# A change to a kernel

A Trainium2 kernel in Tile for eight cores. Each change is traced through the code before it is run; then its result is given, and at the end why.

## The inputs

From the reference program:

~~~python
D_MODEL = 1024
BATCH = 1
SEQ = 1024
DEPTH = 1
DEC_BATCH = 1
DEC_SEQ = 2048
PAST_LEN = 128
FOURIER_GROUPS = 4
FOURIER_GROUP_DIM = 128
FOURIER_WIDTH = FOURIER_GROUPS * FOURIER_GROUP_DIM
N_HEADS = 8
N_KV_HEADS = 2
HEAD_DIM = 64
ATTN_WIDTH = N_HEADS * HEAD_DIM
KV_WIDTH = N_KV_HEADS * HEAD_DIM
WINDOW = 128
BLOCK = 128
N_BUCKETS = 32
MAX_DISTANCE = 128
MIX_WIDTH = FOURIER_WIDTH + ATTN_WIDTH
IN_WIDTH = FOURIER_WIDTH + ATTN_WIDTH + 2 * KV_WIDTH
N_EXPERTS = 16
CAPACITY_FACTOR = 2
D_EXPERT = 1024
EPS = 1e-6
kernel_name = "hybrid_fnet_swa_ec_encoder"
_drawn_inputs = setup_float32
def setup_float32(seed: int = 0) -> dict:
    key = jax.random.key(0)
    ks = jax.random.split(key, 16)
    f32 = jnp.float32
    nrm = lambda k, shape, scale: jax.random.normal(k, shape, f32) * scale
    return {
        "x_prompt": nrm(ks[0], (BATCH, SEQ, D_MODEL), 1.0),
        "x_sample": nrm(ks[1], (DEC_BATCH, DEC_SEQ, D_MODEL), 1.0),
        "w_in": nrm(ks[2], (DEPTH, D_MODEL, IN_WIDTH), D_MODEL ** -0.5),
        "w_fourier": nrm(ks[3], (DEPTH, FOURIER_GROUPS, FOURIER_GROUP_DIM, FOURIER_GROUP_DIM), FOURIER_GROUP_DIM ** -0.5),
        "attn_sink": nrm(ks[4], (DEPTH, N_HEADS), 0.5),
        "rel_bias": nrm(ks[5], (N_BUCKETS, N_HEADS), 0.1),
        "w_out": nrm(ks[6], (DEPTH, MIX_WIDTH, D_MODEL), MIX_WIDTH ** -0.5),
        "norm_mix": 1.0 + nrm(ks[7], (DEPTH, D_MODEL), 0.02),
        "norm_ffn": 1.0 + nrm(ks[8], (DEPTH, D_MODEL), 0.02),
        "w_router": nrm(ks[9], (DEPTH, D_MODEL, N_EXPERTS), D_MODEL ** -0.5),
        "w_gate": nrm(ks[10], (DEPTH, N_EXPERTS, D_MODEL, D_EXPERT), D_MODEL ** -0.5),
        "w_up": nrm(ks[11], (DEPTH, N_EXPERTS, D_MODEL, D_EXPERT), D_MODEL ** -0.5),
        "w_down": nrm(ks[12], (DEPTH, N_EXPERTS, D_EXPERT, D_MODEL), D_EXPERT ** -0.5),
        "norm_final": 1.0 + nrm(ks[13], (D_MODEL,), 0.02),
    }
def setup_float32(seed=0):
    import zlib
    import numpy as np
    out = dict(_drawn_inputs(seed))
    spreads = {}
    factors = {'attn_sink': 8.0,
     'rel_bias': 5.646,
     'norm_mix': 4.055,
     'norm_ffn': 3.86,
     'norm_final': 2.745}
    for name, (base, spread) in spreads.items():
        noise = np.random.default_rng([zlib.crc32(name.encode()), seed]).standard_normal(out[name].shape)
        drawn = base * np.exp(spread * noise) if base else spread * noise
        out[name] = __import__('jax').numpy.asarray(drawn.astype(out[name].dtype))
    for name, factor in factors.items():
        out[name] = (out[name] * factor).astype(out[name].dtype)
    return out
def setup_inputs():
    return {k: jnp.asarray(v).astype(jnp.bfloat16) for k, v in setup_float32(0).items()}
~~~

## The kernel

This version passes the check below. Parts that the changes do not touch are left out, as marked.

~~~python
import ml_dtypes
import numpy as np
import concourse.bass as bass
import concourse.libnrt as libnrt
from concourse import mybir
from concourse.libnrt import PhysicalAddress
from concourse.kernels.custom_comms.operand import get_peer_info
BF = mybir.dt.bfloat16
F16 = mybir.dt.float16
F32 = mybir.dt.float32
U32 = mybir.dt.uint32
AF = mybir.ActivationFunctionType
ALU = mybir.AluOpType
AX = mybir.AxisListType
EPS = 1e-6
NEG = -1e30
GROUPS = [list(range(8))]
KM = 15
NIT = 6
SLO = -127.0
SHI = 1.0
def input_shard_spec():
    e = (None, ("core_a", "core_b", "hbm"), None, None)
    return {"w_gate": e, "w_up": e, "w_down": e}
def t5_bucket(rel):
    ret = np.where(rel > 0, 16, 0)
    n = np.abs(rel)
    large = 8 + (np.log(np.maximum(n, 1).astype(np.float32) / np.float32(8)) / np.float32(np.log(16.0)) * np.float32(8)).astype(np.int32)
    large = np.minimum(large, 15)
    return ret + np.where(n < 8, n, large)
def make_consts():
# ... lines 32 to 49 left out
    same = (q[:, None] == q[None, :]) / np.sqrt(8)
# ... lines 51 to 55 left out
    same = (q8[:, None] == q8[None, :]) / 4.0
# ... lines 57 to 60 left out
    oh = np.zeros((33, 512), np.float32)
    oh[t5_bucket(rel), np.arange(512)] = 1
# ... lines 63 to 69 left out
    c["iota"] = np.tile(np.arange(256), (128, 1)).astype(np.float16)
# ... lines 71 to 93 left out
def kernel(tc, ins, outs):
    nc = tc.nc
    C = make_consts()
    K = {n: nc.inline_tensor(a, name="cst_" + n) for n, a in C.items()}
    pid = nc.partition_id()
    xp, xs = ins["x_prompt"][0], ins["x_sample"][0]
    Hd = [nc.dram_tensor("h_p", [1024, 1024], F16), nc.dram_tensor("h_s", [2048, 1024], F16)]
    Pd = [[nc.dram_tensor("p_p", [1024, 1024], BF)],
          [nc.dram_tensor("p_s0", [2048, 512], BF), nc.dram_tensor("p_s1", [2048, 512], BF)]]
    bd = nc.dram_tensor("bias_d", [8, 512], BF)
# ... lines 104 to 108 left out
    wg0 = ctx.enter_context(tc.sbuf_pool(name="wg0", bufs=1))
    psp = ctx.enter_context(tc.psum_pool(name="ps", bufs=8))
    def ps(shape, dt=F32):
        return psp.tile(shape, dt, tag="bank", name="bank")
    alt = [0]
    def evac(out, in_, eng=None):
        alt[0] += 1
        e = eng or ("v" if alt[0] % 2 else "s")
        if e == "v":
            return nc.vector.tensor_copy(out, in_)
        return nc.scalar.copy(out, in_)
    pacm = tc.sbuf_pool(name="ph1", bufs=1)
    pa = pacm.__enter__()
    def cload(pool, name, shape, dt, src=None, eng=None):
        t = pool.tile(shape, dt, name="c_" + name)
        (eng or nc.sync).dma_start(out=t[:], in_=K[name][:, :] if src is None else src)
        return t
    XC1 = pa.tile([128, 8, 512], BF, name="XCs")
    XS1 = pa.tile([128, 8, 256], BF, name="XSs")
    for _ in range(2):
        pa.tile([128, 8, 384], BF, name="SQ0", tag="SQ", bufs=2)
    for _ in range(2):
        pa.tile([128, 2, 4, 128], F16, name="UV0", tag="UV", bufs=2)
    TW = pa.tile([128, 3, 3, 128], F16, name="TW")
    CW = pa.tile([128, 4, 256], F16, name="CW")
    XS = [pa.tile([128, 8, 128], BF, name="XSp"), XS1]
    ZF = {1: pa.tile([128, 4, 256], F16, name="zfT1"), 0: pa.tile([128, 4, 128], F16, name="zfT0")}
    RBC = {"s1": pa.tile([128, 256], F32, name="rbs1"), "c1": pa.tile([128, 512], F32, name="rbc1"), "s0": pa.tile([128, 128], F32, name="rbs0")}
    Z = pa.tile([128, 512], BF, name="Z")
    WF = pa.tile([128, 4, 128], BF, name="WF")
    XC = [pa.tile([128, 8, 384], BF, name="XCp"), XC1]
    WI = pa.tile([128, 8, 1280], BF, name="WI")
    RBC["c0"] = pa.tile([128, 384], F32, name="rbc0")
    WG = WI[:].bitcast(F16)
    wi = ins["w_in"][0].rearrange("(k p) n -> p k n", p=128)
    def tload(dst, src):
        nc.sync.dma_start_transpose(out=dst, in_=src)
# ... lines 146 to 150 left out
    RB = pa.tile([33, 8], BF, name="RB")
# ... lines 152 to 154 left out
    gm = pa.tile([128, 8], BF, name="gm")
# ... lines 156 to 164 left out
    sink = cp.tile([128, 8], BF, name="sink")
# ... lines 166 to 170 left out
    WO = pb.tile([128, 8, 1024], BF, name="WO", tag="big")
    nc.sync.dma_start(out=WO[:], in_=ins["w_out"][0].rearrange("(k p) n -> p k n", p=128))
    XR = cp.tile([128, 3, 1024], BF, name="XR")
# ... lines 174 to 176 left out
    GF = cp.tile([128, 1024], BF, name="GF")
    nc.sync.dma_start(out=GF[:], in_=ins["norm_ffn"][:, :].to_broadcast([128, 1024]))
    WR = cp.tile([128, 8, 16], BF, name="WR")
# ... lines 180 to 182 left out
    iota = cload(cp, "iota", [128, 256], F16, eng=nc.sync)
    val = cload(cp, "val", [128, 2 * 24 * 4], F16, eng=nc.sync)
    scan = cload(cp, "scan", [128, 96], F32, eng=nc.sync)
    GL = cp.tile([128, 1024], BF, name="GL")
    nc.sync.dma_start(out=GL[:], in_=ins["norm_final"][:].unsqueeze(0).to_broadcast([128, 1024]))
    W = {}
    chain = []
    def bulk(out, in_):
        i = nc.sync.dma_start(out=out, in_=in_)
        if len(chain) >= 2:
            tc.add_manual_dep(i.ins, chain[-2].ins.name, mybir.DependencyInfo(mybir.DependencyClass.Sync, mybir.DependencyReason.DATA), reason="bulk loads in pairs")
        chain.append(i)
    def wload(pool, n, e):
        t = pool.tile([128, 8, 1024], BF, name=f"{n}{e}")
        src = ins["w_" + n][0, e].rearrange("(k p) n -> p k n", p=128)
        for c in range(0, 8, 2):
            bulk(t[:, c:c + 2, :], src[:, c:c + 2, :])
        W[n, e] = t
# ... lines 201 to 205 left out
    epst = cp.tile([128, 1], F32, name="epst")
    nc.vector.memset(epst[:], EPS)
    mhalf = cp.tile([128, 1], F32, name="mhalf")
    nc.vector.memset(mhalf[:], -0.5)
    onesb = pa.tile([128, 128], BF, name="onesb")
    nc.vector.memset(onesb[:], 1.0 / 1024)
    gmf = pa.tile([128, 8], F32, name="gmf")
    nc.vector.tensor_copy(gmf[:], gm[:])
    sinkf = cp.tile([128, 8], F32, name="sinkf")
# ... lines 215 to 217 left out
    bsb = pa.tile([8, 512], BF, name="bsb")
    nc.vector.tensor_copy(bsb[:], pt[:])
    nc.gpsimd.dma_start(out=bd[:, :], in_=bsb[:])
    B1 = pb.tile([128, 8, 384], BF, name="B1", tag="b1")
    src = bd[:, :]
    BQ = pa.tile([128, 8, 384], BF, name="BQ", tag="SQ", bufs=2)
    nc.gpsimd.dma_start(out=BQ[:], in_=bass.AP(tensor=src.tensor, offset=src.offset, ap=[[1, 128], [512, 8], [1, 384]]))
    RTC = {}
    def stats(nm, X, n, tok):
        pt = ps([128, n])
        nt = n // 128
        if tok:
            pt2 = ps([128, 2 * nt])
        for kh in range(2):
            SQ = pa.tile([128, 4, n], BF, name="SQ" + nm, tag="SQ", bufs=2)
            nc.vector.tensor_tensor(SQ[:, 0:2], X[:, 4 * kh:4 * kh + 2], X[:, 4 * kh:4 * kh + 2], ALU.mult)
            nc.scalar.activation(SQ[:, 2:4], X[:, 4 * kh + 2:4 * kh + 4], AF.Square)
            for k in range(4):
                nc.tensor.matmul(pt[:], lhsT=onesb[:], rhs=SQ[:, k, :], start=kh == 0 and k == 0, stop=kh == 1 and k == 3)
            if tok:
                for t in range(nt):
                    for k in range(4):
                        nc.tensor.matmul(pt2[:, kh * nt + t:kh * nt + t + 1], lhsT=SQ[:, k, t * 128:(t + 1) * 128], rhs=onesb[:, 0:1], start=k == 0, stop=k == 3)
        r = RBC[nm]
        nc.scalar.activation(r[:], pt[:], AF.Ln, bias=epst[:])
        nc.scalar.activation(r[:], r[:], AF.Exp, scale=-0.5)
        if tok:
            r = pa.tile([128, nt], F32, name="rt" + nm)
            nc.vector.tensor_copy(r[:], pt2[:, 0:nt])
            nc.vector.tensor_tensor(r[:], r[:], pt2[:, nt:2 * nt], ALU.add)
            nc.scalar.activation(r[:], r[:], AF.Ln, bias=epst[:])
            nc.scalar.activation(r[:], r[:], AF.Exp, scale=-0.5)
            RTC[nm] = r
    stats("s1", XS[1], 256, False)
    stats("c1", XC[1], 512, True)
    for k in range(8):
        if k % 4 == 3:
            nc.gpsimd.tensor_scalar(WG[:, k, :], WI[:, k, :], gmf[:, k:k + 1], 1.0, ALU.mult, ALU.mult)
        else:
            nc.vector.tensor_scalar(WG[:, k, :], WI[:, k, :], gmf[:, k:k + 1], None, ALU.mult)
    for s in range(2):
        pt = ps([128, 512])
# ... lines 260 to 265 left out
    Y = pb.tile([128, 3, 2, 512], F16, name="Y", tag="yy")
    def fourier(seq):
        n = 128 * (1 + seq)
        zfT = ZF[seq]
        for m in range(4):
            pt = ps([128, n])
            for k in range(8):
                nc.tensor.matmul(pt[:], lhsT=WG[:, k, m * 128:(m + 1) * 128], rhs=XS[seq][:, k, :], start=k == 0, stop=k == 7)
            nc.vector.tensor_tensor(zfT[:, m, :], pt[:], RBC[f"s{seq}"][:], ALU.mult)
        for t in range(seq, 1 + 2 * seq):
            l = t - seq
            UV = pa.tile([128, 2, 4, 128], F16, name="UV", tag="UV", bufs=2)
            for gh in range(2):
                pt = ps([128, 2, 2, 128])
                for g2 in range(2):
                    g = gh * 2 + g2
                    nc.tensor.matmul(pt[:, g2].rearrange("p a b -> p (a b)"), lhsT=zfT[:, g, l * 128:(l + 1) * 128], rhs=CW[:, g, :], start=True, stop=True)
                evac(UV[:, :, gh * 2:gh * 2 + 2, :], pt[:].rearrange("p g v d -> p v g d"))
            u = UV[:, 0].rearrange("p g d -> p (g d)")
            v = UV[:, 1].rearrange("p g d -> p (g d)")
            pr = ps([128, 512])
            nc.tensor.matmul(pr[:], lhsT=TW[:, t, 0], rhs=u, start=True, stop=False)
            nc.tensor.matmul(pr[:], lhsT=TW[:, t, 2], rhs=v, start=False, stop=True)
            pi = ps([128, 512])
            nc.tensor.matmul(pi[:], lhsT=TW[:, t, 0], rhs=v, start=True, stop=False)
            nc.tensor.matmul(pi[:], lhsT=TW[:, t, 1], rhs=u, start=False, stop=True)
            evac(Y[:, t, 0, :], pr[:])
            evac(Y[:, t, 1, :], pi[:])
    qT, kT, V = {}, {}, {}
    def qkv(seq):
        nq, nk = (128, 384) if seq == 0 else (256, 512)
        X, rb, rt = XC[seq], RBC[f"c{seq}"], RTC[f"c{seq}"]
        if seq == 0:
            QK = pb.tile([128, 1664], F16, name="QK", tag="g4", bufs=4)
            qT[0] = QK[:, 0:512].rearrange("p (m n) -> p m n", m=4)
            KV = QK[:, 512:1664].rearrange("p (m n) -> p m n", m=3)
        else:
            qT[seq] = pb.tile([128, 4, nq], F16, name=f"qT{seq}", tag="g4", bufs=4)
            KV = pb.tile([128, 3, nk], F16, name=f"KV{seq}", tag="g4", bufs=4)
        kT[seq] = (KV[:, 0, :], KV[:, 2, :])
        V[seq] = KV[:, 1, :].rearrange("p (t d) -> p t d", d=128)
        pt = ps([128, nk])
        for k in range(8):
            nc.tensor.matmul(pt[:], lhsT=WG[:, k, 1024:1152], rhs=X[:, k, :], start=k == 0, stop=k == 7)
        nc.vector.tensor_tensor(kT[seq][0], pt[:], rb[:], ALU.mult)
        nc.scalar.copy(KV[0:64, 2, :], KV[64:128, 0, :])
        nc.scalar.copy(KV[64:128, 2, :], KV[0:64, 0, :])
        yield
        for m in range(4):
            pt = ps([128, nq])
            for k in range(8):
                nc.tensor.matmul(pt[:], lhsT=WG[:, k, 512 + m * 128:640 + m * 128], rhs=X[:, k, 128:128 + nq], start=k == 0, stop=k == 7)
            nc.vector.scalar_tensor_tensor(qT[seq][:, m, :], pt[:], 0.125, rb[:, 128:128 + nq], ALU.mult, ALU.mult)
            yield
        for t in range(nk // 128):
            pt = ps([128, 128])
            for k in range(8):
                nc.tensor.matmul(pt[:], lhsT=X[:, k, t * 128:(t + 1) * 128], rhs=WG[:, k, 1152:1280], start=k == 0, stop=k == 7)
            nc.scalar.activation(V[seq][:, t, :], pt[:], AF.Copy, scale=rt[:, t:t + 1])
            yield
    A = [pb.tile([128, 1, 8, 64], F16, name="Ap"), pb.tile([128, 2, 8, 64], F16, name="As")]
    def attend(seq):
        heads = [(b, h) for b in range(1 + seq) for h in range(8)]
        st = {}
        blk = {}
        def score(i):
            b, h = heads[i]
            if h == 0:
                nm = cp.tile([128, 8], F32, name="nm", tag="nm", bufs=2)
                den = cp.tile([128, 8], F32, name="den", tag="den", bufs=2)
                blk[b] = (nm, den)
            nm, den = blk[b]
            m, par, s = h // 2, h % 2, h // 4
            rows = slice(64 * par, 64 * par + 64)
            ed = {(0, 0): [(0, 0), (1, 256)], (1, 0): [(2, 0)], (1, 1): [(3, 256)]}[seq, b]
            sp = ps([128, 384])
            nc.tensor.matmul(sp[:], lhsT=qT[seq][rows, m, b * 128:(b + 1) * 128], rhs=kT[seq][s ^ par][rows, b * 128:b * 128 + 384], start=True, stop=False)
            for j, (v, c) in enumerate(ed):
                nc.tensor.matmul(sp[:, c:c + 128], lhsT=ident[:], rhs=edge[:, v, :], start=False, stop=j == len(ed) - 1)
            tt = pb.tile([128, 384], F32, name="tt", tag="tt", bufs=3)
            nc.vector.tensor_tensor_reduce(tt[:], sp[:], B1[:, h, :], -1.0, sinkf[:, h:h + 1], ALU.add, ALU.min, accum_out=nm[:, h:h + 1])
            P = pb.tile([128, 384], F16, name="P", tag="P", bufs=4)
            nc.scalar.activation(P[:], tt[:], AF.Exp, bias=nm[:, h:h + 1], scale=-1.0, accum_out=den[:, h:h + 1])
            st[i] = P
        def trans(i):
            P = st.pop(i)
            tp = ps([128, 3, 128], F16)
            for j in range(3):
                nc.tensor.transpose(tp[:, j, :], P[:, j * 128:(j + 1) * 128], ident[:])
            PT = pb.tile([128, 3, 128], F16, name="PT", tag="PT", bufs=3)
            evac(PT[:], tp[:], "s" if i % 8 in (1, 4, 6) else "v")
            st[i, "t"] = PT
        def apply(i):
            b, h = heads[i]
            s = h // 4
            PT = st.pop((i, "t"))
            if h == 0:
                blk[b, "o"] = ps([128, 8, 64])
            op = blk[b, "o"]
            for j in range(3):
                nc.tensor.matmul(op[:, h, :], lhsT=PT[:, j, :], rhs=V[seq][:, b + j, s * 64:s * 64 + 64], start=j == 0, stop=j == 2)
            if h == 7:
                nm, den = blk[b]
                ex = cp.tile([128, 8], F32, name="ex", tag="ex", bufs=2)
                nc.vector.tensor_tensor(ex[:], nm[:], sinkf[:], ALU.subtract)
                nc.scalar.activation(ex[:], ex[:], AF.Exp)
                nc.vector.tensor_tensor(den[:], den[:], ex[:], ALU.add)
                nc.vector.reciprocal(den[:], den[:])
                nc.vector.tensor_tensor(A[seq][:, b], op[:], den[:].unsqueeze(2).to_broadcast([128, 8, 64]), ALU.mult)
        for i in range(len(heads) + 5):
            if i < len(heads):
                score(i)
            if 3 <= i < len(heads) + 3:
                trans(i - 3)
            if i >= 5:
                apply(i - 5)
            yield
    YR = {}
    AR = {}
    def send_y(cc, sem, seq):
        if seq == 0:
            return cc.remote_dma_broadcast_einops(YR[0][:], Y[:, 0].rearrange("p r f -> p (r f)"), remote_sem=sem, rearrange="R (S q) f -> S (R q) f")
        n = 0
        for i in range(2):
            n += cc.remote_dma_broadcast_einops(YR[1][64 * i:64 * i + 64], Y[:, 1 + i].rearrange("p r f -> p (r f)"), remote_sem=sem, rearrange="R (S G q) f -> S (R q) G f", sizes={"G": 2})
        return n
    def send_a(cc, sem, seq):
        return cc.remote_dma_broadcast_einops(AR[seq][:], A[seq][:].rearrange("p t h d -> p (t h d)"), remote_sem=sem, rearrange="R (S q) f -> S (R q) f")
    def send1():
        YR[1] = pb.tile([128, 2, 1024], F16, name="YRs", tag="g4", bufs=4)
        AR[1] = pb.tile([128, 1024], F16, name="ARs")
        with tc.collective(replica_groups=GROUPS, shared_outs=[YR[1][:], AR[1][:]], sems=2, stream="s1") as cc:
            s0, s1 = cc.sems
            i0 = send_y(cc, s0, 1)
            run(attend(1))
            i1 = send_a(cc, s1, 1)
            cc.wait_inc(s0, i0, acquire=[YR[1][:]])
            cc.wait_inc(s1, i1, acquire=[AR[1][:]])
    X1 = cp.tile([128, 3, 1024], F32, name="X1")
    SL = cp.tile([128, 3, 2, 16], F32, name="SL")
    ssx = cp.tile([128, 3, 2], F32, name="ssx")
    RS = [cp.tile([128, 8, 2, 2], F32, name="RSp"), cp.tile([128, 8, 4, 2], F32, name="RSs")]
    H2 = {}
    def rstd_of(ss, out):
        nc.gpsimd.tensor_scalar(out, ss, 1.0 / 1024, EPS, ALU.mult, ALU.add)
        nc.gpsimd.tensor_tensor(out, out, mhalf[:], ALU.pow)
    MTs, PJ = {}, {}
    def warm(n):
        pt = ps([128, 512])
        for _ in range(n):
            nc.tensor.matmul(pt[:], lhsT=ident[:], rhs=WO[:, 0, 0:512], start=True, stop=True)
    def mid_y(seq):
        nt = 1 + seq
        N = 128 * nt
        MT = pb.tile([128, 8, N], F16, name="MT", tag="MT")
        MTs[seq] = MT
        for m in range(4):
            pt = ps([128, N])
            for G in range(nt):
                if seq == 0:
                    o = pt[:]
                    ys = [YR[0][:, r * 512 + m * 128:r * 512 + m * 128 + 128] for r in range(2)]
                    ds = [d2[:, r * 128:(r + 1) * 128] for r in range(2)]
                else:
                    o = pt[:].rearrange("p (x q) -> p x q", q=16)[:, :, 8 * G:8 * G + 8]
                    ys = [YR[1][:, G, r * 512 + m * 128:r * 512 + m * 128 + 128] for r in range(2)]
                    ds = [d2[:, 256 + r * 128:256 + (r + 1) * 128].rearrange("p (x q) -> p x q", q=8) for r in range(2)]
                for r in range(2):
                    nc.tensor.matmul(o, lhsT=ys[r], rhs=ds[r], start=r == 0, stop=r == 1)
            evac(MT[:, m, :], pt[:], "s" if seq == 0 else None)
            if m % 2:
                yield
        for i in range(nt):
            for n in range(2):
                pt = ps([128, 512])
                for k in range(4):
                    nc.tensor.matmul(pt[:], lhsT=MT[:, k, i * 128:(i + 1) * 128], rhs=WO[:, k, n * 512:(n + 1) * 512], start=k == 0, stop=False)
                nc.tensor.matmul(pt[:], lhsT=ident[:], rhs=XR[:, seq + i, n * 512:(n + 1) * 512], start=False, stop=False)
                PJ[seq, i, n] = pt
                yield
    def mid_a(seq):
        nt = 1 + seq
        MT = MTs[seq]
# ... lines 449 to 455 left out
        for i in range(nt):
            t = seq + i
            for n in range(2):
# ... lines 459 to 462 left out
                junk = pb.tile([128, 512], BF, name="junk_s", tag="tt", bufs=3)
                nc.scalar.activation(junk[:], pt[:], AF.Square, accum_out=ssx[:, t, n:n + 1])
                yield
            rs = cp.tile([128, 1], F32, name="rsx", tag="rsx", bufs=2)
# ... lines 467 to 469 left out
            H2[t] = cp.tile([128, 1024], F16, name="H2", tag="H2", bufs=2)
# ... lines 471 to 475 left out
        for i in range(nt):
# ... lines 477 to 480 left out
            hT = pb.tile([128, 8, 128], F16, name="h2T", tag="h2T", bufs=2)
# ... lines 482 to 486 left out
        for i in range(nt):
# ... lines 488 to 491 left out
            mx = cp.tile([128, 1], F32, name="lmx", tag="lmx", bufs=2)
            nc.vector.reduce_max(mx[:], lg[:], axis=AX.X)
            sh = cp.tile([128, 16], F32, name="lsh", tag="lsh", bufs=2)
            nc.vector.tensor_scalar(sh[:], lg[:], mx[:], None, ALU.subtract)
            e = cp.tile([128, 16], F32, name="lex", tag="lex", bufs=2)
            sm = cp.tile([128, 1], F32, name="lsm", tag="lsm", bufs=2)
            nc.scalar.activation(e[:], sh[:], AF.Exp, accum_out=sm[:])
            ls = cp.tile([128, 1], F32, name="lls", tag="lls", bufs=2)
# ... lines 500 to 511 left out
        yield
    def send_rs(cc, sem, seq):
        nt = 1 + seq
        return cc.remote_dma_broadcast_einops(RS[seq][:], SL[:, seq:seq + nt].rearrange("p t v (S e) -> p (t v) S e", S=8), remote_sem=sem, rearrange="R p t S e -> S p R t e")
    def send_h(cc, sem, seq):
        nt = 1 + seq
        n = 0
        for i in range(nt):
            o = Hd[seq][:, :].rearrange("(r t p) f -> t r p f", r=8, t=nt)[i]
            n += cc.remote_dma_broadcast_einops(o, H2[seq + i][:], remote_sem=sem, repeat="R p f -> S R p f")
        return n
    GT, IX = {}, {}
    p3 = cp
    def topk(seq):
        nt = 1 + seq
        ncol = 8 * nt
        cap = 128 * nt
        n = f"{seq}"
        s = p3.tile([128, 2, ncol], F32, name="s" + n)
        nc.vector.tensor_copy(s[:].rearrange("p e (t r) -> p e t r", t=nt), RS[seq][:].rearrange("p r (t v) e -> p e t r v", v=2)[:, :, :, :, 0])
        lo = p3.tile([128, 2], F32, name="lo" + n)
        nc.vector.memset(lo[:], SLO)
        hi = p3.tile([128, 2], F32, name="hi" + n)
        T = [p3.tile([128, KM], F32, name=f"T{e}", tag=f"T{e}") for e in range(2)]
        base = p3.tile([128, 2, KM], F32, name="base", tag="base")
        M = [p3.tile([128, KM, ncol], F16, name=f"M{e}", tag=f"M{e}") for e in range(2)]
        cnt = [p3.tile([128, KM], F32, name=f"cnt{e}", tag=f"cnt{e}") for e in range(2)]
        mst = p3.tile([128, 2], F32, name="mst", tag="mst")
        def stp(it):
            return steps[:, it * 2 * KM:(it + 1) * 2 * KM].rearrange("p (e m) -> p e m", e=2)
        for e in range(2):
            nc.vector.tensor_scalar(T[e][:], stp(0)[:, e], SLO, None, ALU.add)
        for it in range(NIT):
# ... lines 545 to 549 left out
            if it == 1:
                v0 = 0 if seq == 0 else 64
                vt = val[:, v0:v0 + 8 * ncol].rearrange("p (e c v) -> p e c v", e=2, v=4)
                gx = p3.tile([128, 2, ncol], F32, name="gx" + n)
                nc.vector.tensor_copy(gx[:].rearrange("p e (t r) -> p e t r", t=nt), RS[seq][:].rearrange("p r (t v) e -> p e t r v", v=2)[:, :, :, :, 1])
                nc.vector.tensor_copy(vt[:, :, :, 2], gx[:])
                nc.vector.tensor_tensor(vt[:, :, :, 3], gx[:], vt[:, :, :, 2], ALU.subtract)
            yield
            pts = [ps([128, KM, ncol]) for e in range(2)]
            for e in range(2):
                nc.tensor.matmul(pts[e][:].rearrange("p a b -> p (a b)"), lhsT=pfx[:, 384:512], rhs=M[e][:].rearrange("p m c -> p (m c)"), start=True, stop=True)
            for e in range(2):
                nc.vector.tensor_reduce(cnt[e][:], pts[e][:], axis=AX.X, op=ALU.add)
            for e in range(2):
                nc.vector.tensor_scalar(cnt[e][:], cnt[e][:], cap - 0.5, 0.0, ALU.is_ge, ALU.add, accum_out=mst[:, e:e + 1])
            if it < NIT - 1:
                for e in range(2):
                    nc.vector.scalar_tensor_tensor(T[e][:], mst[:, e:e + 1].to_broadcast([128, KM]), step, base[:, e], ALU.mult, ALU.add)
            nc.vector.scalar_tensor_tensor(lo[:], mst[:], step, lo[:], ALU.mult, ALU.add)
        nc.vector.tensor_scalar(hi[:], lo[:], step, None, ALU.add)
        sel = p3.tile([128, 2, 2, ncol], F16, name="sel" + n)
        inc = p3.tile([128, 2, 2, ncol], F32, name="inc" + n)
        ge = p3.tile([128, 2, ncol], F32, name="ge" + n)
        nc.vector.tensor_tensor(sel[:, 0], s[:], hi[:].unsqueeze(2).to_broadcast([128, 2, ncol]), ALU.is_ge)
        nc.vector.tensor_tensor(ge[:], s[:], lo[:].unsqueeze(2).to_broadcast([128, 2, ncol]), ALU.is_ge)
        nc.vector.tensor_tensor(sel[:, 1], ge[:], sel[:, 0], ALU.subtract)
        sc = scan[:, 0:32] if seq == 0 else scan[:, 32:96]
        nc.vector.tensor_tensor_scan(inc[:].rearrange("p a e c -> p (a e c)"), sc, sel[:].rearrange("p a e c -> p (a e c)"), 0.0, ALU.mult, ALU.add)
        exc = p3.tile([128, 2, 2, ncol], F16, name="exc" + n)
        nc.vector.tensor_tensor(exc[:], inc[:], sel[:], ALU.subtract)
        tot = p3.tile([128, 4], F16, name="tot" + n)
        nc.vector.tensor_copy(tot[:], inc[:].rearrange("p a e c -> p (a e) c")[:, :, ncol - 1])
        yield
        pt = ps([128, 4 * ncol + 4])
        nc.tensor.matmul(pt[:, 4 * ncol:4 * ncol + 4], lhsT=pfx[:, 384:512], rhs=tot[:], start=True, stop=True)
        pv = pt[:, 0:4 * ncol].rearrange("p (a c) -> p a c", a=4)
        nc.tensor.matmul(pv, lhsT=pfx[:, 128:256], rhs=exc[:].rearrange("p a e c -> p (a e) c"), start=True, stop=False)
        nc.tensor.matmul(pv, lhsT=pfx[:, 256:384], rhs=sel[:].rearrange("p a e c -> p (a e) c"), start=False, stop=False)
        nc.tensor.matmul(pv, lhsT=pfx[:, 0:128], rhs=tot[:].unsqueeze(2).to_broadcast([128, 4, ncol]), start=False, stop=True)
        pos = p3.tile([128, 4 * ncol + 4], F32, name="pos" + n)
        nc.vector.tensor_copy(pos[:], pt[:])
        pg = pos[:, 0:2 * ncol].rearrange("p (e c) -> p e c", e=2)
        pe = pos[:, 2 * ncol:4 * ncol].rearrange("p (e c) -> p e c", e=2)
        ng = pos[:, 4 * ncol:4 * ncol + 2].unsqueeze(2).to_broadcast([128, 2, ncol])
        nc.vector.tensor_tensor(pe, pe, ng, ALU.add)
        nc.vector.tensor_tensor(pg, pg, pe, ALU.subtract)
        nc.vector.tensor_tensor(pg, pg, sel[:, 0], ALU.mult)
        nc.vector.tensor_tensor(pe, pe, pg, ALU.add)
        nc.vector.tensor_scalar(ge[:], ge[:], -4096.0, 4096.0, ALU.mult, ALU.add)
        nc.vector.tensor_tensor(pe, pe, ge[:], ALU.add)
        yield
        npool = 2 * seq
        ohp = {}
        for e in range(2):
            for c in range(ncol - npool, ncol):
                oh = pb.tile([128, cap], F16, name="ohp", tag="P", bufs=4)
                nc.gpsimd.tensor_scalar(oh[:], iota[:, 0:cap], pe[:, e, c:c + 1], 0.0, ALU.is_equal, ALU.add)
                ohp[e, c] = oh
        for e in range(2):
            pts = [ps([128, 4]) for _ in range(nt)]
            for c in range(ncol):
                if (e, c) in ohp:
                    oh = ohp[e, c]
                else:
                    oh = p3.tile([128, cap], F16, name="oh", tag="oh", bufs=4)
                    nc.vector.tensor_scalar(oh[:], iota[:, 0:cap], pe[:, e, c:c + 1], None, ALU.is_equal)
                for q in range(nt):
                    nc.tensor.matmul(pts[q][:], lhsT=oh[:, q * 128:(q + 1) * 128], rhs=vt[:, e, c, :], start=c == 0, stop=c == ncol - 1)
                if c % 8 == 7:
                    yield
            for q in range(nt):
                g4 = p3.tile([128, 4], F32, name=f"g4_{seq}{e}{q}")
                nc.vector.tensor_copy(g4[:], pts[q][:])
                ix = p3.tile([128, 1], U32, name=f"ix_{seq}{e}{q}")
                nc.vector.scalar_tensor_tensor(ix[:], g4[:, 0:1], 128.0, g4[:, 1:2], ALU.mult, ALU.add)
                gt = p3.tile([128, 1], F32, name=f"gt_{seq}{e}{q}")
                nc.vector.tensor_tensor(gt[:], g4[:, 2:3], g4[:, 3:4], ALU.add)
                IX[seq, e, q] = ix
                GT[seq, e, q] = gt
            gather(seq, e)
    HT = {}
    XT = {}
    FF = []
    XE = []
    def gather(seq, e):
        for q in range(1 + seq):
            i = {(1, 0, 0): 0, (1, 0, 1): 1, (0, 0, 0): 2, (1, 1, 0): 3, (1, 1, 1): 4, (0, 1, 0): 5}[seq, e, q]
            if i % 3 == 0:
                XE.append(pb.tile([128, 3, 1024], F16, name="XE", tag="b1" if i else "yy"))
            xe = XE[i // 3][:, i % 3, :]
            nc.gpsimd.indirect_dma_start(out=xe, out_offset=None, in_=Hd[seq][:, :], in_offset=bass.IndirectOffsetOnAxis(ap=IX[seq, e, q][:, 0:1], axis=0))
            XT[seq, e, q] = xe
    def gateup(seq, e):
        nt = 1 + seq
        N = 128 * nt
        if seq == 0:
            XH = pb.tile([128, 2, 8, N], F16, name="XH", tag="MT")
            xT = XH[:, 0]
        else:
            xT = pb.tile([128, 8, N], F16, name="xT", tag="g4", bufs=4)
        for q in range(nt):
            xe = XT[seq, e, q]
            pt = ps([128, 8, 128], F16)
            for k in range(8):
                nc.tensor.transpose(pt[:, k, :], xe[:, k * 128:(k + 1) * 128], ident[:])
            evac(xT[:, 0:4, q * 128:(q + 1) * 128], pt[:, 0:4], "s")
            evac(xT[:, 4:8, q * 128:(q + 1) * 128], pt[:, 4:8], "v")
        if seq == 0:
            hT = XH[:, 1].bitcast(BF)
        else:
            hT = pb.tile([128, 8, N], BF, name="hidT", tag="g4", bufs=4)
        pend = []
        def act(f, pg, pu):
            sg = pb.tile([128, N], F32, name="sg", tag="tt", bufs=3)
            nc.scalar.activation(sg[:], pg[:], AF.Silu)
            nc.vector.tensor_tensor(hT[:, f, :], sg[:], pu[:], ALU.mult)
        HT[seq, e] = hT
        yield
        for f in range(8):
            pg = ps([128, N])
            for k in range(8):
                nc.tensor.matmul(pg[:], lhsT=W["gate", e][:, k, f * 128:(f + 1) * 128], rhs=xT[:, k, :], start=k == 0, stop=k == 7)
            yield
            pu = ps([128, N])
            for k in range(8):
                nc.tensor.matmul(pu[:], lhsT=W["up", e][:, k, f * 128:(f + 1) * 128], rhs=xT[:, k, :], start=k == 0, stop=k == 7)
            if pend:
                act(*pend.pop())
            pend.append((f, pg, pu))
            yield
        act(*pend.pop())
    def down(seq, e, half):
        w = 1024 if seq == 0 else 512
        prev = None
        for q in range(1 + seq):
            if seq == 0:
                ye = pb.tile([128, w], BF, name="ye", tag="junk")
            else:
                ye = pb.tile([128, w], BF, name="ye", tag="P", bufs=4)
            for n in range(w // 512):
                pt = ps([128, 512])
                c = half * 512 + n * 512
                for f in range(8):
                    nc.tensor.matmul(pt[:], lhsT=HT[seq, e][:, f, q * 128:(q + 1) * 128], rhs=W["down", e][:, f, c:c + 512], start=f == 0, stop=f == 7)
                    if f == 3:
                        yield
                nc.scalar.activation(ye[:, n * 512:n * 512 + 256], pt[:, 0:256], AF.Copy, scale=GT[seq, e, q][:])
                nc.vector.tensor_scalar(ye[:, n * 512 + 256:(n + 1) * 512], pt[:, 256:512], GT[seq, e, q][:], None, ALU.mult)
            i = nc.gpsimd.indirect_dma_start(out=Pd[seq][half][:, :], out_offset=bass.IndirectOffsetOnAxis(ap=IX[seq, e, q][:, 0:1], axis=0), in_=ye[:], in_offset=None, compute_op=ALU.add)
            if prev is not None:
                tc.declare_no_dep(i.ins, prev.ins, reason="one expert's slots name distinct rows")
            prev = i
            yield
    def partials(cc, sems, seq, half, MO):
        nt = 1 + seq
        D = Pd[seq][half][:, :]
        for t in range(nt):
            if seq == 0:
                inc = cc.remote_dma_broadcast_einops(MO[:, t], D, remote_sem=sems[t], rearrange="R (S p) f -> S p R f")
            else:
                inc = cc.remote_dma_broadcast_einops(MO[:, t], D.rearrange("(S t p) f -> t S p f", S=8, t=nt)[t], remote_sem=sems[t], rearrange="R S p f -> S p R f")
            cc.wait_inc(sems[t], inc, acquire=[MO[:, t]])
    def fold(seq, half, MO, t):
        w = 1024 // (1 + seq)
        for n in range(w // 512):
            pt = ps([128, 512])
            for r in range(8):
                nc.tensor.matmul(pt[:], lhsT=ident[:], rhs=MO[:, t, r, n * 512:(n + 1) * 512], start=r == 0, stop=r == 7)
            c = half * 512 + n * 512
            last = nc.vector.tensor_tensor(X1[:, seq + t, c:c + 512], X1[:, seq + t, c:c + 512], pt[:], ALU.add)
            junk = pb.tile([128, 512], BF, name="junk3", tag="junk")
            nc.scalar.activation(junk[:], X1[:, seq + t, c:c + 512], AF.Square, accum_out=ssf[:, seq + t, c // 512:c // 512 + 1])
        return last
    ssf = cp.tile([128, 3, 2], F32, name="ssf")
    def final(t):
        rs = cp.tile([128, 1], F32, name="rsf", tag="rsx", bufs=2)
        nc.vector.tensor_tensor(rs[:], ssf[:, t, 0:1], ssf[:, t, 1:2], ALU.add)
        rstd_of(rs[:], rs[:])
        FO = cp.tile([128, 1024], BF, name="FO", tag="H2", bufs=2)
        nc.vector.scalar_tensor_tensor(FO[:], X1[:, t, :], rs[:], GL[:], ALU.mult, ALU.mult)
        return FO
    def store(t, F, r, cs=slice(0, 1024)):
        if t == 0:
            o = outs[0][0].rearrange("(h S q) d -> S h q d", h=8, S=8)[r]
        else:
            o = outs[1][0].rearrange("(h i S q) d -> i S h q d", h=8, i=2, S=8)[t - 1, r]
        return (nc.scalar if r % 2 and t == 2 else nc.sync).dma_start(out=o[:, :, cs], in_=F[:, r, cs])
    def to_rank0(cc, sems, F, FO, wait):
        for arm in tc.SwitchCoreId([mybir.EngineType.Pool]):
            r = arm.logical % 8
            pas = [PhysicalAddress.from_phys(libnrt.logical_to_physical_core_id(arm.logical - r + q, arm.node_id_4), node_id=arm.node_id_4) for q in range(8)]
            pi = get_peer_info(arm.pa, pas[0])
            for n in range(2):
                c = slice(n * 512, (n + 1) * 512)
                cc.remote_dma(F[:, r, c], FO[:, c], remote_sem=sems[n], pid=pi.peer_pid, routing_id=pi.peer_routing_id, dma_engine_mask=pi.peer_dma_mask)
            if r == 0 and wait:
                n = sum(bin(get_peer_info(q, pas[0]).peer_dma_mask).count("1") for q in pas)
                for i, w in enumerate(cc.sems[4:8]):
                    cc.wait_inc(w, n, acquire=[FF[i // 2][:, :, (i % 2) * 512:(i % 2) * 512 + 512]])
    def run(g, n=None):
        c = 0
        while n is None or c < n:
            try:
                next(g)
            except StopIteration:
                return False
            c += 1
        return True
    def lim(g, n):
        for _ in range(n):
            if not run(g, 1):
                return
            yield
    def weave(*gs):
        live = [[g, a, 0.0] for g, a in gs]
        while live:
            for it in list(live):
                it[2] += it[1]
                while it[2] >= 1:
                    it[2] -= 1
                    if not run(it[0], 1):
                        live.remove(it)
                        break
    fourier(1)
    run(qkv(1))
    send1()
    stats("s0", XS[0], 128, False)
    stats("c0", XC[0], 384, True)
    run(mid_y(1))
    fourier(0)
    ET = mybir.EngineType
    with tc.manual_schedule(engines={ET.PE, ET.DVE, ET.Activation, ET.Pool}):
        YR[0] = pb.tile([128, 1024], F16, name="YRp")
        AR[0] = pb.tile([128, 512], F16, name="ARp")
        with tc.collective(replica_groups=GROUPS, shared_outs=[YR[0][:], AR[0][:], RS[0][:], RS[1][:], Hd[0][:, :], Hd[1][:, :]], sems=6, stream="s2") as cc:
            sy, sa, sr0, sh0, sr1, sh1 = cc.sems
            ny = send_y(cc, sy, 0)
            qk = qkv(0)
            ma = mid_a(1)
            run(ma, 3)
            weave((ma, 1.0), (qk, 0.9))
            pacm.__exit__(None, None, None)
            pw = ctx.enter_context(tc.sbuf_pool(name="pw", bufs=1, reuse_waits="tile"))
            for e in range(2):
                for n in ("gate", "up", "down"):
                    if (n, e) not in W:
                        wload(pw, n, e)
            nr1 = send_rs(cc, sr1, 1)
            nh1 = send_h(cc, sh1, 1)
            at = attend(0)
            run(at, 4)
            cc.wait_inc(sr1, nr1, acquire=[RS[1][:]])
            cc.wait_inc(sh1, nh1, acquire=[Hd[1][:, :]])
            t1 = topk(1)
            weave((lim(t1, 6), 1.0), (at, 1.6))
            na = send_a(cc, sa, 0)
            cc.wait_inc(sy, ny, acquire=[YR[0][:]])
            cc.wait_inc(sa, na, acquire=[AR[0][:]])
            def mid0():
                yield from mid_y(0)
                yield from mid_a(0)
                nr0 = send_rs(cc, sr0, 0)
                nh0 = send_h(cc, sh0, 0)
                cc.wait_inc(sr0, nr0, acquire=[RS[0][:]])
                cc.wait_inc(sh0, nh0, acquire=[Hd[0][:, :]])
            weave((t1, 1.0), (mid0(), 1.5))
            def moe1():
                yield from gateup(1, 0)
                yield from down(1, 0, 0)
                yield from down(1, 0, 1)
            m1 = moe1()
            run(m1, 2)
            weave((m1, 1.0), (topk(0), 0.5))
    if True:
        g11 = gateup(1, 1)
        run(g11, 5)
        for e in range(2):
            run(gateup(0, e))
            run(down(0, e, 0))
        run(g11, 2)
        F = [pw.tile([128, 8, 1024], BF, name="F1", tag="up0"), pw.tile([128, 8, 1024], BF, name="F2", tag="down0")]
        FF.extend(F)
        for f in F:
            for c in range(0, 8, 2):
                (nc.vector if c % 4 else nc.gpsimd).memset(f[:, c:c + 2], 0.0)
        MP = pb.tile([128, 1, 8, 1024], BF, name="MP", tag="big")
        with tc.collective(replica_groups=GROUPS, shared_outs=[MP[:]], sems=1, stream="s0") as cc:
            partials(cc, cc.sems, 0, 0, MP)
        run(g11, 8)
        fold(0, 0, MP, 0)
        FO = final(0)
        FP = pb.tile([128, 8, 1024], BF, name="FP", tag="big")
        with tc.collective(replica_groups=GROUPS, shared_outs=[FP[:]], sems=1, stream="s0") as cc:
            inc = cc.remote_dma_broadcast_einops(FP[:], FO[:], remote_sem=cc.sems[0], repeat="R p f -> S p R f")
            cc.wait_inc(cc.sems[0], inc, acquire=[FP[:]])
        run(g11)
        MO = [wg0.tile([128, 2, 8, 512], BF, name="MO0", tag="gate0"), pw.tile([128, 2, 8, 512], BF, name="MO1", tag="gate1")]
        with tc.collective(replica_groups=GROUPS, shared_outs=[MO[0][:], MO[1][:], F[0][:], F[1][:]], sems=8, stream="s1") as cc:
            run(down(1, 1, 0))
            partials(cc, cc.sems[0:2], 1, 0, MO[0])
            run(down(1, 1, 1))
            partials(cc, cc.sems[2:4], 1, 1, MO[1])
            for t in range(2):
                anchor = fold(1, 0, MO[0], t)
            for r in range(8):
                i = store(0, FP, r)
                tc.add_manual_dep(i.ins, anchor.ins.name, mybir.DependencyInfo(mybir.DependencyClass.Sync, mybir.DependencyReason.DATA), reason="leave the queue to the exchanges")
            for t in range(2):
                fold(1, 1, MO[1], t)
                FO = final(1 + t)
                to_rank0(cc, cc.sems[4 + 2 * t:6 + 2 * t], F[t], FO, t == 1)
        for t in range(2):
            for n in range(2):
                for r in range(8):
                    store(1 + t, F[t], r, slice(n * 512, n * 512 + 512))
    ctx.close()
~~~

## The check

Each version is built for the chip and then run in the instruction-level simulator with its race detector on. The run must end, and the outputs must be finite and agree with the reference within bounds. A version can fail by a data race, a semaphore race, a deadlock, NaN or inf, wrong values, a read of memory that it has not written, or a refusal by the build. The simulator fills memory that was never written with NaN and refuses most reads of bytes that still belong to an earlier tile. Tile gives a tile its slot at its first write; tiles of one tag take their slots in the order in which the code first writes them, while other ready work may be reordered; a deadlock over slots is found when the kernel is built.

## Change 1, to the kernel above

~~~diff
--- before.py
+++ after.py
@@ -272,6 +272,7 @@
             for k in range(8):
                 nc.tensor.matmul(pt[:], lhsT=WG[:, k, m * 128:(m + 1) * 128], rhs=XS[seq][:, k, :], start=k == 0, stop=k == 7)
             nc.vector.tensor_tensor(zfT[:, m, :], pt[:], RBC[f"s{seq}"][:], ALU.mult)
+            yield
         for t in range(seq, 1 + 2 * seq):
             l = t - seq
             UV = pa.tile([128, 2, 4, 128], F16, name="UV", tag="UV", bufs=2)
@@ -281,6 +282,7 @@
                     g = gh * 2 + g2
                     nc.tensor.matmul(pt[:, g2].rearrange("p a b -> p (a b)"), lhsT=zfT[:, g, l * 128:(l + 1) * 128], rhs=CW[:, g, :], start=True, stop=True)
                 evac(UV[:, :, gh * 2:gh * 2 + 2, :], pt[:].rearrange("p g v d -> p v g d"))
+            yield
             u = UV[:, 0].rearrange("p g d -> p (g d)")
             v = UV[:, 1].rearrange("p g d -> p (g d)")
             pr = ps([128, 512])
@@ -291,6 +293,7 @@
             nc.tensor.matmul(pi[:], lhsT=TW[:, t, 1], rhs=u, start=False, stop=True)
             evac(Y[:, t, 0, :], pr[:])
             evac(Y[:, t, 1, :], pi[:])
+            yield
     qT, kT, V = {}, {}, {}
     def qkv(seq):
         nq, nk = (128, 384) if seq == 0 else (256, 512)
@@ -607,16 +610,19 @@
                 ohp[e, c] = oh
         for e in range(2):
             pts = [ps([128, 4]) for _ in range(nt)]
-            for c in range(ncol):
-                if (e, c) in ohp:
-                    oh = ohp[e, c]
-                else:
-                    oh = p3.tile([128, cap], F16, name="oh", tag="oh", bufs=4)
-                    nc.vector.tensor_scalar(oh[:], iota[:, 0:cap], pe[:, e, c:c + 1], None, ALU.is_equal)
-                for q in range(nt):
-                    nc.tensor.matmul(pts[q][:], lhsT=oh[:, q * 128:(q + 1) * 128], rhs=vt[:, e, c, :], start=c == 0, stop=c == ncol - 1)
-                if c % 8 == 7:
-                    yield
+            for c in range(0, ncol, 4):
+                ohs = []
+                for j in range(c, c + 4):
+                    if (e, j) in ohp:
+                        oh = ohp[e, j]
+                    else:
+                        oh = p3.tile([128, cap], F16, name="oh", tag="oh", bufs=4)
+                        nc.vector.tensor_scalar(oh[:], iota[:, 0:cap], pe[:, e, j:j + 1], None, ALU.is_equal)
+                    ohs.append(oh)
+                yield
+                for j in range(4):
+                    for q in range(nt):
+                        nc.tensor.matmul(pts[q][:], lhsT=ohs[j][:, q * 128:(q + 1) * 128], rhs=vt[:, e, c + j, :], start=c + j == 0, stop=c + j == ncol - 1)
             for q in range(nt):
                 g4 = p3.tile([128, 4], F32, name=f"g4_{seq}{e}{q}")
                 nc.vector.tensor_copy(g4[:], pts[q][:])
@@ -661,8 +667,13 @@
         pend = []
         def act(f, pg, pu):
             sg = pb.tile([128, N], F32, name="sg", tag="tt", bufs=3)
-            nc.scalar.activation(sg[:], pg[:], AF.Silu)
-            nc.vector.tensor_tensor(hT[:, f, :], sg[:], pu[:], ALU.mult)
+            if (seq, e) == (1, 0):
+                nc.scalar.activation(sg[:], pg[:], AF.Tanh, scale=0.5)
+                nc.vector.scalar_tensor_tensor(sg[:], sg[:], 1.0, pg[:], ALU.add, ALU.mult)
+                nc.vector.scalar_tensor_tensor(hT[:, f, :], sg[:], 0.5, pu[:], ALU.mult, ALU.mult)
+            else:
+                nc.scalar.activation(sg[:], pg[:], AF.Silu)
+                nc.vector.tensor_tensor(hT[:, f, :], sg[:], pu[:], ALU.mult)
         HT[seq, e] = hT
         yield
         for f in range(8):
@@ -728,24 +739,22 @@
         FO = cp.tile([128, 1024], BF, name="FO", tag="H2", bufs=2)
         nc.vector.scalar_tensor_tensor(FO[:], X1[:, t, :], rs[:], GL[:], ALU.mult, ALU.mult)
         return FO
-    def store(t, F, r, cs=slice(0, 1024)):
+    def store(t, F, r):
         if t == 0:
             o = outs[0][0].rearrange("(h S q) d -> S h q d", h=8, S=8)[r]
         else:
             o = outs[1][0].rearrange("(h i S q) d -> i S h q d", h=8, i=2, S=8)[t - 1, r]
-        return (nc.scalar if r % 2 and t == 2 else nc.sync).dma_start(out=o[:, :, cs], in_=F[:, r, cs])
-    def to_rank0(cc, sems, F, FO, wait):
+        return (nc.scalar if r % 2 and t == 2 else nc.sync).dma_start(out=o, in_=F[:, r, :])
+    def to_rank0(cc, sem, F, FO, wait):
         for arm in tc.SwitchCoreId([mybir.EngineType.Pool]):
             r = arm.logical % 8
             pas = [PhysicalAddress.from_phys(libnrt.logical_to_physical_core_id(arm.logical - r + q, arm.node_id_4), node_id=arm.node_id_4) for q in range(8)]
             pi = get_peer_info(arm.pa, pas[0])
-            for n in range(2):
-                c = slice(n * 512, (n + 1) * 512)
-                cc.remote_dma(F[:, r, c], FO[:, c], remote_sem=sems[n], pid=pi.peer_pid, routing_id=pi.peer_routing_id, dma_engine_mask=pi.peer_dma_mask)
+            cc.remote_dma(F[:, r, :], FO[:], remote_sem=sem, pid=pi.peer_pid, routing_id=pi.peer_routing_id, dma_engine_mask=pi.peer_dma_mask)
             if r == 0 and wait:
                 n = sum(bin(get_peer_info(q, pas[0]).peer_dma_mask).count("1") for q in pas)
-                for i, w in enumerate(cc.sems[4:8]):
-                    cc.wait_inc(w, n, acquire=[FF[i // 2][:, :, (i % 2) * 512:(i % 2) * 512 + 512]])
+                for i, w in enumerate(cc.sems[4:6]):
+                    cc.wait_inc(w, n, acquire=[FF[i][:]])
     def run(g, n=None):
         c = 0
         while n is None or c < n:
@@ -770,80 +779,81 @@
                     if not run(it[0], 1):
                         live.remove(it)
                         break
-    fourier(1)
+    run(fourier(1))
     run(qkv(1))
     send1()
     stats("s0", XS[0], 128, False)
     stats("c0", XC[0], 384, True)
     run(mid_y(1))
-    fourier(0)
     ET = mybir.EngineType
     with tc.manual_schedule(engines={ET.PE, ET.DVE, ET.Activation, ET.Pool}):
         YR[0] = pb.tile([128, 1024], F16, name="YRp")
         AR[0] = pb.tile([128, 512], F16, name="ARp")
         with tc.collective(replica_groups=GROUPS, shared_outs=[YR[0][:], AR[0][:], RS[0][:], RS[1][:], Hd[0][:, :], Hd[1][:, :]], sems=6, stream="s2") as cc:
             sy, sa, sr0, sh0, sr1, sh1 = cc.sems
-            ny = send_y(cc, sy, 0)
-            qk = qkv(0)
-            ma = mid_a(1)
-            run(ma, 3)
-            weave((ma, 1.0), (qk, 0.9))
+            run(mid_a(1))
+            nr1 = send_rs(cc, sr1, 1)
+            nh1 = send_h(cc, sh1, 1)
+            cc.wait_inc(sr1, nr1, acquire=[RS[1][:]])
+            cc.wait_inc(sh1, nh1, acquire=[Hd[1][:, :]])
+            def ph0():
+                yield from fourier(0)
+                yield from qkv(0)
+            p0, t1 = ph0(), topk(1)
+            run(p0, 4)
+            weave((lim(t1, 8), 1.0), (p0, 1.6))
             pacm.__exit__(None, None, None)
             pw = ctx.enter_context(tc.sbuf_pool(name="pw", bufs=1, reuse_waits="tile"))
             for e in range(2):
                 for n in ("gate", "up", "down"):
                     if (n, e) not in W:
                         wload(pw, n, e)
-            nr1 = send_rs(cc, sr1, 1)
-            nh1 = send_h(cc, sh1, 1)
+            ny = send_y(cc, sy, 0)
+            run(t1)
+            cc.wait_inc(sy, ny, acquire=[YR[0][:]])
             at = attend(0)
-            run(at, 4)
-            cc.wait_inc(sr1, nr1, acquire=[RS[1][:]])
-            cc.wait_inc(sh1, nh1, acquire=[Hd[1][:, :]])
-            t1 = topk(1)
-            weave((lim(t1, 6), 1.0), (at, 1.6))
+            run(at, 5)
+            g10 = gateup(1, 0)
+            run(g10, 1)
+            weave((lim(g10, 10), 1.0), (at, 1.0))
             na = send_a(cc, sa, 0)
-            cc.wait_inc(sy, ny, acquire=[YR[0][:]])
             cc.wait_inc(sa, na, acquire=[AR[0][:]])
-            def mid0():
-                yield from mid_y(0)
-                yield from mid_a(0)
-                nr0 = send_rs(cc, sr0, 0)
-                nh0 = send_h(cc, sh0, 0)
-                cc.wait_inc(sr0, nr0, acquire=[RS[0][:]])
-                cc.wait_inc(sh0, nh0, acquire=[Hd[0][:, :]])
-            weave((t1, 1.0), (mid0(), 1.5))
-            def moe1():
-                yield from gateup(1, 0)
+            weave((g10, 1.0), (mid_y(0), 1.0))
+            def dn10():
                 yield from down(1, 0, 0)
                 yield from down(1, 0, 1)
-            m1 = moe1()
-            run(m1, 2)
-            weave((m1, 1.0), (topk(0), 0.5))
+            d10 = dn10()
+            nc.scalar.preload_act_table_set("natural_log_exp_and_others")
+            weave((d10, 1.0), (mid_a(0), 1.0))
+            nr0 = send_rs(cc, sr0, 0)
+            nh0 = send_h(cc, sh0, 0)
+            cc.wait_inc(sr0, nr0, acquire=[RS[0][:]])
+            cc.wait_inc(sh0, nh0, acquire=[Hd[0][:, :]])
+            g11 = gateup(1, 1)
+            run(g11, 3)
+            tk = topk(0)
+            weave((lim(g11, 14), 1.0), (lim(tk, 8), 0.6))
+            run(tk)
     if True:
-        g11 = gateup(1, 1)
-        run(g11, 5)
         for e in range(2):
             run(gateup(0, e))
             run(down(0, e, 0))
-        run(g11, 2)
         F = [pw.tile([128, 8, 1024], BF, name="F1", tag="up0"), pw.tile([128, 8, 1024], BF, name="F2", tag="down0")]
         FF.extend(F)
         for f in F:
             for c in range(0, 8, 2):
                 (nc.vector if c % 4 else nc.gpsimd).memset(f[:, c:c + 2], 0.0)
+        run(g11)
         MP = pb.tile([128, 1, 8, 1024], BF, name="MP", tag="big")
         with tc.collective(replica_groups=GROUPS, shared_outs=[MP[:]], sems=1, stream="s0") as cc:
             partials(cc, cc.sems, 0, 0, MP)
-        run(g11, 8)
+        MO = [wg0.tile([128, 2, 8, 512], BF, name="MO0", tag="gate0"), pw.tile([128, 2, 8, 512], BF, name="MO1", tag="gate1")]
         fold(0, 0, MP, 0)
         FO = final(0)
         FP = pb.tile([128, 8, 1024], BF, name="FP", tag="big")
         with tc.collective(replica_groups=GROUPS, shared_outs=[FP[:]], sems=1, stream="s0") as cc:
             inc = cc.remote_dma_broadcast_einops(FP[:], FO[:], remote_sem=cc.sems[0], repeat="R p f -> S p R f")
             cc.wait_inc(cc.sems[0], inc, acquire=[FP[:]])
-        run(g11)
-        MO = [wg0.tile([128, 2, 8, 512], BF, name="MO0", tag="gate0"), pw.tile([128, 2, 8, 512], BF, name="MO1", tag="gate1")]
         with tc.collective(replica_groups=GROUPS, shared_outs=[MO[0][:], MO[1][:], F[0][:], F[1][:]], sems=8, stream="s1") as cc:
             run(down(1, 1, 0))
             partials(cc, cc.sems[0:2], 1, 0, MO[0])
@@ -857,9 +867,8 @@
             for t in range(2):
                 fold(1, 1, MO[1], t)
                 FO = final(1 + t)
-                to_rank0(cc, cc.sems[4 + 2 * t:6 + 2 * t], F[t], FO, t == 1)
+                to_rank0(cc, cc.sems[4 + t], F[t], FO, t == 1)
         for t in range(2):
-            for n in range(2):
-                for r in range(8):
-                    store(1 + t, F[t], r, slice(n * 512, n * 512 + 512))
+            for r in range(8):
+                store(1 + t, F[t], r)
     ctx.close()
~~~

### Trace

1. Hunks in order.
 - `fourier` becomes a generator (`yield` after each `zfT`, after the `UV` evacuations, after `Y`).
 - `topk` builds one-hots in groups of four (tag `oh`, bufs 4), then yields, then multiplies.
 - `act` uses Tanh for (1, 0) (tag `tt`, banks `pg`, `pu`).
 - `store` and `to_rank0` go from halves to whole rows, one semaphore per tile.
 - The driver: `mid_a(1)` and its sends come first. `fourier(0)` and `qkv(0)` are woven with `topk(1)`, which ends before `attend(0)`. `gateup(1, 0)` is woven with attention and `mid_y(0)`, `down(1, 0, .)` with `mid_a(0)`, `gateup(1, 1)` with `topk(0)`. A table preload is added.
 - The tail: `run(g11)` and `MO = [...]` move up, and the stores lose their half loop.

2. `fourier` as generator. Is any call left unconsumed? `run(fourier(1))` exhausts one; `yield from fourier(0)` sits in `ph0`. Sequence 0 has `range(0, 1)`: 4+1+1 = 6 yields. `qkv(0)` has 1+4+3 = 8. `run(p0, 4)` takes four, and `weave` keeps both generators until `run` returns False, so all of `p0` is issued before `pacm.__exit__`. Every printed reader of the `ph1` tiles precedes the exit, and `wload` into `pw` follows it.

3. `topk` groups. Before its one-hot loop the generator yields 6+2 = 8 times, so `lim(t1, 8)` stops just before `ohp`, and `run(t1)` does the rest. Sequence 1, ncol 16:
 - First trip c=0: `oh` 0..3 fill four slots, yield, then matmuls with `start` at `c + j == 0` only.
 - Middle trip c=4: the first `oh` waits for the matmul of j=0, which is earlier in the PE's code order.
 - Last trip c=12: j=12, 13 take `oh`, 14 and 15 take `ohp[e, 14]` and `ohp[e, 15]`; `stop` falls at 15.

 Could DVE and PE wait on each other? PE group c needs DVE group c; DVE group c+4 needs PE group c. That chain runs one way. `pts[0]` and `pts[1]` lie in separate banks, so neither start clears the other's written bits.

4. `ohp` and tag `P` (bufs 4). `ohp` takes four: (0,14), (0,15), (1,14), (1,15). All are read within `run(t1)`, before `attend(0)` writes its first `P`. During attention, `score(i)` precedes `trans(i - 3)`, so four are live at most. The `ye` of `down(1, 0, .)` come after the last `P`.

5. `gather` inside `run(t1)`, tag `yy`. `XE[0]` takes the slot of `Y`. The last reader of `Y` is `send_y(cc, sy, 0)`, now issued after `fourier(0)` and before `run(t1)`. The gather waits for that send's read of local bytes, which `wait_inc(sy, ...)` does not stand for, since it counts arrivals. Nothing the send needs comes later on Pool.

6. Tag `b1`. `gather(1, 1)` has i=3, so `XE[1]` takes the slot of `B1`, while `attend(0)`, traced afterwards, still reads `B1[:, h, :]`. Does this close a cycle?
 - A release depends on all accessors, so Pool's gather waits for the eight DVE score instructions of `attend(0)`.
 - Those need `qT`, `kT`, `edge`, `B1`, `sinkf`, and slots of `tt` and `P`. All are produced by PE, DVE and ACT, or by earlier Pool work.
 - The woven `g10` reads `XT[1, 0, q]`, both in `XE[0]`, gathered ahead of the blocked instruction.
 - Its weights come on the sync queue.
 - Behind the blocked gather on Pool stand `wait_inc(sy, ...)` and `send_a`. Attention needs neither; `mid_y(0)` needs the first, after attention.

 So Pool stalls and DVE runs on. The slot changes hands after the last score, and `g11` reads `XE[1]` later still. There is no overwrite either, since the slot is given only on release.

7. Tag `g4`, bufs 4: qT1, KV1, YRs, QK, then xT10, hidT10, xT11, hidT11. The first two old tiles end with `attend(1)`, YRs with `mid_y(1)`, QK with `attend(0)`. `g10` needs two slots during `attend(0)`; three are free. `g11` starts after both `attend(0)` and `down(1, 0, 1)`. This closes.

8. PSUM, eight banks.
 - `g10` with `attend(0)`: `pend` 2, new pair 2, `op` 1, `sp` or `tp` 1: six.
 - `g10` with `mid_y(0)`: four, two `PJ`, one `pt`: seven.
 - `down` with `mid_a(0)`: one and two `PJ`, plus bodies partly left out.
 - `g11` with `topk(0)`: four plus two `pts`.
 - `g11` has 1+16 yields; 3+14 = 17 leave the last `pg`, `pu` held. `gateup(0, e)` adds four and `down` one: seven.

9. Tanh arm. silu(g) = 0.5·g·(1+tanh(g/2)). `(sg + 1) * pg`, then `(sg * 0.5) * pu`. Each DVE instruction has one SBUF and one PSUM input, as the PSUM page of the Trainium skill requires (at most one tensor from PSUM). The in-place `sg` has the same pattern in and out. The preload's set name is one that the ScalarE page lists, holding exp and ln. A preload alters no data, and a load is put before each activation that needs one.

10. Exchanges inside `s2`. Pool order: send rs1, h1; wait sr1, sh1; send y; wait sy; send a; wait sa; send rs0, h0; wait. On each core every send precedes the wait that peers satisfy. `topk(1)` reads `RS[1]` and `Hd[1]` after both acquires, `mid_y(0)` reads `YR[0]` after its own, and `topk(0)` follows sr0 and sh0. `SL[:, 1:3]` is sent while `mid_a(0)` writes `SL[:, 0]`: disjoint. `H2[0]` reuses a slot only after its send releases it.

11. `to_rank0`. One transfer of `F[:, r, :]` per peer and tile, on `cc.sems[4 + t]`: 4 and 5. Rank 0 waits on `cc.sems[4:6]` for n, the sum of mask bits, the per-half count of before, so one wait now covers one whole row from each peer. `acquire=[FF[i][:]]` covers what the stores read. Semaphores 6 and 7 get neither increments nor waits. `o` keeps shape [8, 16, 1024] against [128, 1024].

12. Tail. `F1` takes `up0` after `gateup(0, 0)` and `gateup(1, 0)`; `F2` takes `down0` after the expert 0 downs. `run(g11)` only issues the pending `act`. The `MO` tiles get their slots at first write, after the readers of gate0 and gate1.

13. Weighing. The riskiest new access is the gather into the slot of `B1` before `attend(0)` reads it. Release on all accessors, with no Pool work that attention needs behind the gather, closes it. Lines left out in `mid_a` and `topk` remain unseen. No fault follows from the printed lines, so the forecast is that the version will pass.

Verdict before the run: it passes the check (chance of passing: 77 in 100).

### Result

The version passed the check.

## Why change 1 passed

A near version deadlocked:

~~~text
concourse.bass_interp.DeadlockException: Deadlock detected!
Tile MP_2827 (needed by I-2829, InstRemoteDMABroadcastHostgenTriggerAnt from kernel.py::850) is waiting for a slot of tag 'big' of pool 'mid' (bufs=1); all of that tag's slots are held by WO_175.
Tile F1_2814 (needed by I-2816, InstMemset from kernel.py::847) is waiting for a slot of tag 'up0' of pool 'pw' (bufs=1); all of that tag's slots are held by up0_1320.
Tile XE_1427 (needed by I-1430, InstDMACopy from kernel.py::646) is waiting for a slot of tag 'yy' of pool 'mid' (bufs=1); all of that tag's slots are held by Y_343.
[cut]
~~~

From that version to this one (the hunks that bear on the fault; 2 others are left out):

~~~diff
--- before.py
+++ after.py
@@ -811,6 +809,6 @@
                     if (n, e) not in W:
                         wload(pw, n, e)
+            ny = send_y(cc, sy, 0)
             run(t1)
-            ny = send_y(cc, sy, 0)
             cc.wait_inc(sy, ny, acquire=[YR[0][:]])
             at = attend(0)
~~~

The place most easily broken is the slot of tag `yy`. `XE[0]` of `gather(1, 0)`, issued inside `run(t1)`, takes the slot of `Y`, and the last reader of `Y` is `send_y(cc, sy, 0)`. Tags hand their slot over only when every accessor of the old tile is done, and Pool is under `manual_schedule`, so its instructions keep the order written. This version writes `ny = send_y(cc, sy, 0)` before `run(t1)`: the send stands ahead of the gather on Pool, reads `Y`, and the slot comes free.

The near version has the two lines the other way round. There the gather heads Pool's order and waits for a slot that only a later Pool instruction can release. Its message says so: `XE_1427`, needed by the DMA copy `I-1430`, waits for tag `yy`, "held by Y_343". The lines on `MP_2827` and `F1_2814` name later work: `WO` is still needed by `mid_y(0)`, which needs the exchange, and `up0` by `gateup(1, 0)`, which needs the gathered rows. Both likely follow from the first stall.

The second gather, into the slot of `B1`, does precede the reads in `attend(0)`, but those need nothing from Pool behind it.

On a chip. No chip run of this version is shown, and a pass in the simulator leaves that open.

The trace in hindsight. The forecast was right. Step 5 decided it: it names the `yy` slot, `Y`'s last reader and the order of `send_y` before `run(t1)`. Step 13 ranks the `B1` gather as riskiest, though the near version's stall is at `yy`; the step 6 argument stands.

Step 10 is false in "Pool order: send rs1, h1; wait sr1, sh1; send y; wait sy": `wait_inc` by default executes nothing and holds no engine; later accesses of the acquired buffers wait. Step 6 repeats it: "Behind the blocked gather on Pool stand `wait_inc(sy, ...)` and `send_a`"; of those two, only `send_a` stands there. The same holds for "Rank 0 waits on `cc.sems[4:6]`" in step 11: the arm only declares the count, and the later stores of `F` wait for it.

Step 8's `mid_a` count rests partly on left-out lines. The pass settles that doubt.

To carry over. When a change reorders sends and gathers on an engine with a manual schedule, list each single-slot tag and check that the old tile's last reader on that engine is written before the new tile's first write.
